# A change to a kernel

A Trainium2 kernel in Tile. Each change is traced through the code before it is run; then its result is given, and at the end why.

## The inputs

From the reference program:

~~~python
D_MODEL = 1024
BATCH = 1
SEQ = 1024
DEPTH = 2
DEC_BATCH = 1
DEC_SEQ = 32
PAST_LEN = 512
CHUNK = 64
N_EVEN = (DEPTH + 1) // 2
N_ODD = DEPTH // 2
PLE_DIM = 256
D_FF = -(-8 * D_MODEL // (3 * 256)) * 256
DEEPNORM_ALPHA = (2 * DEPTH) ** 0.25
DEEPNORM_BETA = (8 * DEPTH) ** -0.25
POOL_WIDTH = D_MODEL // 2
POOL_WINDOWS = (2, 4, 8, 16)
POOL_GROUP = POOL_WIDTH // len(POOL_WINDOWS)
POOL_HIST = max(POOL_WINDOWS) - 1
CONV_WIDTH = D_MODEL // 2
CONV_K = 3
EVEN_PROJ = POOL_WIDTH + 3 * CONV_WIDTH
SGU_WIDTH = D_MODEL // 2
SGU_BLOCK = 128
SGU_GROUPS = 4
SGU_GDIM = SGU_WIDTH // SGU_GROUPS
SSM_INNER = D_MODEL // 2
SSM_HEADDIM = 64
SSM_HEADS = SSM_INNER // SSM_HEADDIM
SSM_GROUPS = 2
SSM_STATE = 128
SSM_CONV_K = 4
SSM_XBC = SSM_INNER + 2 * SSM_GROUPS * SSM_STATE
ODD_PROJ = 2 * SGU_WIDTH + SSM_INNER + SSM_XBC + SSM_HEADS
MIX_WIDTH = D_MODEL
kernel_name = 'hybrid_pool_conv_sgu_ssd_stream_step'
_first_inputs = setup_inputs
~~~

The reference program's inputs, by name, type and shape:

~~~text
x_prompt: float32 [1, 1024, 1024]
x_sample: float32 [1, 32, 1024]
p_prompt: float32 [2, 1, 1024, 256]
p_sample: float32 [2, 1, 32, 256]
state_pool: float32 [1, 1, 15, 512]
state_conv: float32 [1, 1, 2, 512]
state_ssm_conv: float32 [1, 1, 3, 1024]
state_ssm: float32 [1, 1, 8, 64, 128]
w_in_even: float32 [1, 1024, 2048]
pool_mix_w: float32 [1, 4, 128, 128]
pool_scale: float32 [1, 512]
conv_w: float32 [1, 3, 512]
w_out_even: float32 [1, 1024, 1024]
w_in_odd: float32 [1, 1024, 2568]
sgu_w: float32 [1, 4, 128, 128]
sgu_b: float32 [1, 4, 128]
sgu_ln_g: float32 [1, 512]
sgu_ln_b: float32 [1, 512]
ssm_conv_w: float32 [1, 4, 1024]
ssm_conv_b: float32 [1, 1024]
ssm_dt_bias: float32 [1, 8]
ssm_a_log: float32 [1, 8]
ssm_d: float32 [1, 8]
ssm_norm_w: float32 [1, 512]
w_out_odd: float32 [1, 1024, 1024]
ln1_g: float32 [2, 1024]
ln1_b: float32 [2, 1024]
ln2_g: float32 [2, 1024]
ln2_b: float32 [2, 1024]
w_ff1: float32 [2, 1024, 2816]
w_ff3: float32 [2, 1024, 2816]
w_ff2: float32 [2, 2816, 1024]
w_ple: float32 [2, 256, 1024]
w_ple_gate: float32 [2, 1024, 1024]
~~~

## The kernel

This version passes the check below. Parts that the changes do not touch are left out, as marked.

~~~python
from contextlib import ExitStack
import numpy as np
import concourse.bass as bass
from concourse import mybir
F32 = mybir.dt.float32
F32R = mybir.dt.float32r
AF = mybir.ActivationFunctionType
ALU = mybir.AluOpType
PSUM = bass.MemoryType.PSUM
DRAM = bass.MemoryType.DRAM
P = 128
SEQ, DEC = 1024, 32
T = SEQ + DEC
D = 1024
KD = D // P
DFF = 2816
NF = DFF // P
NG = NF // 2
ALPHA = 4.0**0.25
EPS = 1e-5
CH = [(0, 384), (384, 384), (768, 288)]
TH = T // 2
WINDOWS = (2, 4, 8, 16)
DV = 520
UNIT = 2 * DV
# ... lines 26 to 31 stand in the diff
    if tt < 8:
        return 2, (tt - 6) * P, P
    return 2, 256, DEC
def col(ap, n):
    return ap.unsqueeze(2).to_broadcast([ap.shape[0], ap.shape[1], n])
# ... lines 37 to 43 stand in the diff
        self.rest = None
        return self.pool.tile([P, 2, T], F32R, tag="w", name=f"w{self.count}", bufs=4)
    def half(self):
        if self.rest is None:
            t = self.place()
            self.rest = t[:, :, TH:TH + 512]
# ... lines 50 to 58 stand in the diff
        self.count += 1
        return self.temps.tile([P, TH], F32, tag="bf", name=f"bf{self.count}", bufs=self.temp_bufs)[:, :n]
    def split(self, t, x):
        hi, lo = t[:, 0, :], t[:, 1, :]
        self.nc.scalar.activation(hi, x, AF.Copy)
        self.nc.vector.tensor_tensor(lo, x, hi.bitcast(F32), op=ALU.subtract)
        return hi, lo
    def sub(self, a, b, op=ALU.subtract):
        t = self.temp(a.shape[1])
        self.nc.vector.tensor_tensor(t, a, b, op=op)
        return t
    def _make(self, order):
        for kind, key, src in order:
            if kind == "steps":
                yield from src()
# ... lines 74 to 79 stand in the diff
                r0, r1 = (self.raw(v) for v in src)
                a11, a12, a21, a22 = (r[:, h * 512:(h + 1) * 512] for r in (r0, r1) for h in range(2))
                own = lambda x: (key, 1, self.split(self.half(), x))
                if kind != "sums":
                    yield own(a11)
                    yield own(a12)
                s1 = self.sub(a21, a22, ALU.add)
                s2 = self.sub(s1, a11)
                if kind == "own":
                    yield own(self.sub(a12, s2))
                    continue
                yield own(s2)
                if kind == "all":
                    yield own(s1)
                yield own(self.sub(a11, a21))
                if kind == "sums":
                    yield own(s1)
# ... lines 97 to 103 stand in the diff
                return
            self.made.append(item)
    def get(self, *keys):
        while len(self.made) < len(keys):
            self.made.append(next(self.items))
        out = []
        for key in keys:
            k, _, value = self.made.pop(0)
            assert k == key, (k, key)
# ... lines 113 to 119 stand in the diff
            order.append(("unit", (name, i), a[name][i]))
    for layer in range(2):
        if layer == 0:
            add("w_in0", 2, 3, 0, 1)
            for i in (0, 2):
                for j in range(3):
                    order.append(("all", ("conv", j, i), [a["w_in0"][4 + 3 * (i + k) + j] for k in range(2)]))
        else:
            for name, n in (("w_xbc", 8), ("w_dv", 4), ("w_u", 4), ("w_z", 4)):
                add(name, *range(n))
        add(f"w_out{layer}", *range(8))
        for f in range(2):
            add(f"w1_{layer}", f)
            add(f"w3_{layer}", f)
        def blocks(kind, g):
            for w in (1, 3):
                order.append((kind, (layer, w, g), [a[f"w{w}_{layer}"][2 * g + i] for i in range(2)]))
# ... lines 137 to 143 stand in the diff
        for _ in range(2):
            add(f"w_gate{layer}", *range(KD))
    return order
class Later(list):
    def __init__(self, kernel):
        super().__init__([None] * len(CH))
        self.kernel, self.pieces = kernel, [0] * len(CH)
    def __getitem__(self, c):
        while self.pieces[c] < KD // 2:
            self.kernel.step()
        return super().__getitem__(c)
class Kernel:
# ... lines 156 to 158 left out
    def defer(self, us, fn):
        self.deferred.append((self.pe_us + us, fn))
    def step(self):
        self.deferred.sort(key=lambda d: d[0])
        self.deferred.pop(0)[1]()
    def flush(self):
        while self.deferred:
            self.step()
    def passed(self, columns):
        self.pe_us += columns / 2400
        while self.deferred and min(d[0] for d in self.deferred) <= self.pe_us:
            self.step()
# ... lines 171 to 174 left out
        nc.tensor.matmul(ps, wh, xh, start=first, stop=False)
        nc.tensor.matmul(ps, wl, xh, start=False, stop=False)
        nc.tensor.matmul(ps, wh, xl, start=False, stop=last)
    def bank(self, tag="mm"):
        self.nbank = getattr(self, "nbank", 0) + 1
        return self.psum.tile([P, 512], F32, tag=tag, name=f"{tag}{self.nbank}", bufs=self.psum_bufs[tag])
    def feature_mm(self, w, x, c, kk=KD, sel=None, k0=0):
        n = CH[c][1]
        ps = self.bank()
        for k in range(kk):
            self.mm3(ps[:, :n], w, sel(k), x[c], k0 + k, 0, n, k == 0, k == kk - 1)
        self.passed(3 * kk * n)
        return ps
    @staticmethod
    def in_sel(k):
        return (slice(None), slice(k * P, (k + 1) * P))
    def build(self):
        nc, tc, a = self.nc, self.tc, self.a
        with ExitStack() as ctx:
# ... lines 194 to 200 stand in the diff
            self.mp = mp.enter_context(tc.tile_pool(name="mix0", bufs=1, reuse_waits="tile"))
            xraw = self.mp.tile([P, KD, T], F32, tag="yf", name="xraw")
            xin = a["xT"]
            (t0, n) = CH[0]
            nc.sync.dma_start(out=xraw[:, 0:2, t0:t0 + n], in_=xin[:, 0:2, t0:t0 + n])
            self.w.prefetch()
            for c, (t0, n) in enumerate(CH):
                for k in range(0 if c else 2, KD, 2):
                    nc.sync.dma_start(out=xraw[:, k:k + 2, t0:t0 + n], in_=xin[:, k:k + 2, t0:t0 + n])
            cst = const.tile([P, 3 * P + 64], F32, name="cst")
            nc.sync.dma_start(out=cst, in_=a["cst"])
            self.ident, self.tri, self.ones = (cst[:, i * P:(i + 1) * P] for i in range(3))
            self.inv = cst[:, 3 * P:3 * P + 64].rearrange("p (g t) -> p g t", g=4)
            prm = const.tile([P, 124], F32, name="prm")
            nc.sync.dma_start(out=prm, in_=a["prm"])
            self.ln = prm[:, 0:64].rearrange("p (l s m) -> p l s m", l=4, s=2)
            self.pscale = prm[:, 64:68]
            self.cw = prm[:, 68:80].rearrange("p (k m) -> p k m", k=3)
            self.scw = prm[:, 80:112].rearrange("p (k m) -> p k m", k=4)
            self.scb = prm[:, 112:120]
            self.nw = prm[:, 120:124]
            self.mhalf = const.tile([P, 8], F32, name="mhalf")
            nc.vector.memset(self.mhalf, -0.5)
            nc.vector.tensor_scalar(out=self.ones, in0=self.ones, scalar1=1.0 / D, scalar2=None, op0=ALU.mult)
            for c in range(3):
# ... lines 226 to 231 stand in the diff
                if layer == 0:
                    self.layer0_mixer(self.x, xraw)
                    mp.close()
                else:
                    self.layer1_mixer(self.x)
                with ExitStack() as stack:
                    self.hp = stack.enter_context(tc.tile_pool(name=f"h{layer}", bufs=1, reuse_waits="tile"))
# ... lines 239 to 249 stand in the diff
        self.xh, self.xl = (self.const.tile([P, KD, T], dtype, tag=f"x{q}", name=f"x{q}{name}", bufs=1) for q in "hl")
        self.x = [[x[:, :, t0:t0 + n] for x in (self.xh, self.xl)] for t0, n in CH]
    def split(self, x, ks, src):
        nc = self.nc
        nc.scalar.activation(x[0][:, ks, :], src, AF.Copy)
        nc.vector.tensor_tensor(x[1][:, ks, :], src, x[0][:, ks, :].bitcast(F32), op=ALU.subtract)
    def residual(self, c):
        t0, n = CH[c]
        self.nc.sync.dma_start(out=self.acc[c], in_=self.a["xT"][:, :, t0:t0 + n])
    def layer0_mixer(self, x, xraw):
        nc, tc, a, mp = self.nc, self.tc, self.a, self.mp
        with ExitStack() as ctx:
            self.psum = ctx.enter_context(
                tc.tile_pool(name="ps0", bufs=1, space=PSUM, reuse_waits="tile")
            )
            self.psum_bufs = {"ms": 2, "mm": 6, "q": 3}
# ... lines 266 to 270 left out
            t3 = mp.tile([P, 8, TH], F32R, name="t3mix")
            t12 = self.const.tile([P, 16, TH], F32R, tag="stream", name="t12mix", bufs=1)
            t1, t2, t3 = ([t[:, o:o + 4, :] for o in (b, b + 4)] for t, b in ((t12, 0), (t12, 8), (t3, 0)))
            lo, up, h1, h2 = slice(0, 4), slice(4, 8), slice(0, TH), slice(TH, T)
            b11, b21, b22, t4 = (
                [v[:, k, t] for v in (self.xh, self.xl)] for k, t in ((lo, h1), (up, h1), (up, h2), (lo, h2))
            )
            self.ops = {1: b11, 2: b21, 3: b22, 4: t4, 5: t1, 6: t2, 7: t3}
            with ExitStack() as stack:
                self.pooling(stack, x, xraw, wg, pool_out, (t1, t2, t3))
            nc.scalar.dma_start(out=a["o_pool"], in_=pool_out)
            with ExitStack() as stack:
                self.gated_conv(stack, conv_out, t2, t4, b21)
            nc.scalar.dma_start(out=a["o_conv"], in_=conv_out)
    def pooling(self, stack, x, xraw, wg, pool_out, sums):
        nc, tc, a, mp = self.nc, self.tc, self.a, self.mp
        W = 15 + SEQ + 15 + DEC
        pp = stack.enter_context(tc.tile_pool(name="pooling", bufs=1, reuse_waits="tile"))
        ps0, self.psum = self.psum, stack.enter_context(
            tc.tile_pool(name="ps0a", bufs=1, space=PSUM, reuse_waits="tile")
        )
        zeros = pp.tile([P, T], F32, tag="d", name="zeros", bufs=1)[:, :CH[0][1]]
        nc.vector.memset(zeros, 0.0)
        ps = self.bank()
        for _ in range(WARM):
            nc.tensor.matmul(ps[:, :CH[0][1]], zeros[:, :P], zeros, start=True, stop=True)
        yf = None
        for g0 in (2, 0):
            units = self.w.get(("w_in0", g0), ("w_in0", g0 + 1))
            if yf is None:
                self.block_sums(xraw, *sums)
            us = []
            for i in range(2):
# ... lines 304 to 306 left out
                us.append(u)
            for c, (t0, n) in enumerate(CH):
                for w, u in zip(units, us):
                    ps = self.feature_mm(w, x, c, sel=self.in_sel)
                    if c < 2:
                        nc.scalar.activation(u[:, 15 + t0:15 + t0 + n], ps[:, :n], AF.Copy)
                    else:
                        nc.scalar.activation(u[:, 15 + t0:15 + SEQ], ps[:, :SEQ - t0], AF.Copy)
                        nc.scalar.activation(u[:, 30 + SEQ:W], ps[:, SEQ - t0:n], AF.Copy)
            if yf is None:
                yf = self.yf = mp.tile([P, KD, T], F32, tag="yf", name="yf")
            for i, u in enumerate(us):
                g = g0 + i
                s, step = u, 1
                while step < WINDOWS[g]:
                    s2 = pp.tile([P, W], F32, tag="s", name=f"s{g}_{step}", bufs=2)
                    nc.vector.tensor_tensor(
                        s2[:, 2 * step - 1:W], s[:, 2 * step - 1:W], s[:, step - 1:W - step], op=ALU.add
                    )
                    s, step = s2, 2 * step
                d = pp.tile([P, T], F32, tag="d", name=f"d{g}", bufs=1)
                r = 1.0 / WINDOWS[g]
                for o, i0, n in ((0, 15, SEQ), (SEQ, 30 + SEQ, DEC)):
                    nc.vector.scalar_tensor_tensor(
                        out=d[:, o:o + n], in0=s[:, i0:i0 + n], scalar=r, in1=u[:, i0:i0 + n],
                        op0=ALU.mult, op1=ALU.subtract,
                    )
                nc.vector.tensor_tensor(d[:, 0:16], s[:, 15:31], self.inv[:, g, :], op=ALU.mult)
                nc.vector.tensor_tensor(d[:, 0:16], d[:, 0:16], u[:, 15:31], op=ALU.subtract)
                nc.scalar.activation(pool_out[:, g, 0:15], u[:, SEQ:SEQ + 15], AF.Copy)
                nc.scalar.activation(pool_out[:, g, 15:30], u[:, W - 15:W], AF.Copy)
                for t0, n in CH:
                    self.nbank += 1
                    ps = ps0.tile([P, 512], F32, tag="ms", name=f"ms{self.nbank}", bufs=2)
                    nc.tensor.matmul(ps[:, :n], wg[:, g, :], d[:, t0:t0 + n], start=True, stop=True)
                    nc.scalar.activation(yf[:, g, t0:t0 + n], ps[:, :n], AF.Copy, scale=self.pscale[:, g:g + 1])
    def gated_conv(self, stack, conv_out, t2, t4, b21):
        nc, tc, a, yf = self.nc, self.tc, self.a, self.yf
        cp = stack.enter_context(tc.tile_pool(name="conv0", bufs=1, reuse_waits="tile"))
        self.psum = stack.enter_context(tc.tile_pool(name="ps0b", bufs=1, space=PSUM, reuse_waits="tile"))
        d = cp.tile([P, 4, TH], F32, tag="chp", name="t4mix", bufs=1)
        sub = lambda o, x, y, op=ALU.subtract: nc.vector.tensor_tensor(o, x, y, op=op)
        sub(d, b21[0].bitcast(F32), t2[0].bitcast(F32))
        sub(d, d, b21[1].bitcast(F32), ALU.add)
        sub(d, d, t2[1].bitcast(F32))
        nc.scalar.activation(t4[0], d, AF.Copy)
        sub(t4[1], d, t4[0].bitcast(F32))
        def parts(ks, tok):
            for k in ks:
                self.split([v[:, :, tok] for v in (self.xh, self.xl)], slice(k, k + 2), yf[:, k:k + 2, tok])
        for i in (0, 2):
            tail = i == 2
            cs = cp.tile([P, 2, T], F32, tag="cs", name=f"cs{i}", bufs=1)
            self.quad(("conv", 0, i), cs, None, AF.Copy)
            chp = cp.tile([P, 2, 4 + T], F32, tag="chp", name=f"chp{i}", bufs=1)
# ... lines 362 to 364 left out
            self.quad(("conv", 1, i), chp[:, :, 2:2 + T], cs)
            nc.vector.tensor_copy(hist[:, :, 2:4], chp[:, :, 2 + SEQ:4 + SEQ])
            nc.scalar.activation(conv_out[:, i:i + 2, 0:2], chp[:, :, SEQ:SEQ + 2], AF.Copy)
            nc.scalar.activation(conv_out[:, i:i + 2, 2:4], chp[:, :, T:T + 2], AF.Copy)
            cv = cp.tile([P, 2, T], F32, tag="cs", name=f"cv{i}", bufs=1)
            for m in range(2):
                for o, src, n in ((0, chp, T), (SEQ, hist, 2)):
# ... lines 372 to 378 left out
            def free(p):
# ... lines 380 to 384 left out
                if p == 5:
                    self.stream = self.const.tile([P, KD, T], F32, tag="stream", name="stream", bufs=1)
# ... lines 387 to 395 left out
    def layer1_mixer(self, x):
        nc, tc, a = self.nc, self.tc, self.a
        W = 3 + SEQ + 3 + DEC
        with ExitStack() as ctx:
            mp = ctx.enter_context(tc.tile_pool(name="mix1", bufs=1, reuse_waits="tile"))
            self.psum = ctx.enter_context(
                tc.tile_pool(name="ps1", bufs=1, space=PSUM, reuse_waits="tile")
# ... lines 403 to 420 left out
            cp = tc.tile_pool(name="conv1", bufs=1, reuse_waits="tile")
# ... lines 422 to 459 left out
            self.sp = ctx.enter_context(tc.tile_pool(name="scan1", bufs=1, reuse_waits="tile"))
# ... lines 461 to 464 left out
            for (tt, c0), ps in self.token_mm("w_dv", x, DV, [(0, 264), (264, 256)]):
                _, _, L = tok_loc(tt)
# ... lines 467 to 518 left out
    def token_mm(self, name, x, width, parts):
# ... lines 520 to 522 left out
        def some(job, ps, ks):
            tt, c0, cols = job
            c, off, L = tok_loc(tt)
            for k in ks:
                hi, lo = units[k // 2]
                s = slice((k % 2) * width + c0, (k % 2) * width + c0 + cols)
                xh, xl = x[c][0][:, k, off:off + L], x[c][1][:, k, off:off + L]
                o = ps[:L, :cols]
                nc.tensor.matmul(o, xh, hi[:, s], start=k == 0, stop=False)
                nc.tensor.matmul(o, xh, lo[:, s], start=False, stop=False)
                nc.tensor.matmul(o, xl, hi[:, s], start=False, stop=k == KD - 1)
            self.passed(3 * len(ks) * cols)
        at = 0
        while at < len(jobs):
            n = 3 if at in (0, len(jobs) - 3) else 1
            split = 6 if at == 0 else 4 if n == 3 else KD
# ... lines 539 to 547 left out
    def softplus(self):
# ... lines 549 to 552 left out
        e, s, s2, q = t("sp_e"), t("sp_s"), t("sp_s2"), t("sp_q")
# ... lines 554 to 558 left out
        nc.vector.tensor_tensor(s2, s, s, op=ALU.mult)
# ... lines 560 to 574 left out
        ps = self.bank("ms")
# ... lines 576 to 582 left out
        ps = self.bank("ms")
# ... lines 584 to 594 left out
        def t(shape, tag, bufs=1):
# ... lines 596 to 637 left out
    def ssd_out(self, tt, eb, xdt, xend, xD, bt, dcy):
# ... lines 639 to 643 left out
        def t(shape, tag, bufs=1):
            return self.sp.tile([P, *shape], F32, tag=tag, name=f"{tag}_{tt}", bufs=bufs)
        yi = self.bank("ms")
# ... lines 647 to 655 left out
        if h0 is not None:
            yo = self.bank("ms")
# ... lines 658 to 665 left out
        sb = self.bank("ms")
# ... lines 667 to 673 left out
        if h0 is None:
# ... lines 675 to 684 left out
    def gate(self, tt, z):
        nc = self.nc
        _, _, L = tok_loc(tt)
        y, z = self.ys[tt][:L, :], z[:L, :]
        def t(shape, tag, bufs=1):
            return self.sp.tile([P, *shape], F32, tag=tag, name=f"{tag}_{tt}", bufs=bufs)
# ... lines 691 to 699 left out
        for g in range(2):
            s = slice(g * 256, (g + 1) * 256)
            nc.scalar.activation(y[:, s], y[:, s], AF.Copy, scale=r[:L, g:g + 1])
    def sgu(self, tt, v):
# ... lines 704 to 712 left out
        nc.vector.tensor_scalar(
            out=v, in0=v, scalar1=mv[:L, 0:1], scalar2=mv[:L, 1:2], op0=ALU.subtract, op1=ALU.mult
# ... lines 715 to 720 left out
    def sgu_out(self, tt, v):
        nc = self.nc
        c, off, L = tok_loc(tt)
        ps = self.bank("ms")
# ... lines 725 to 730 left out
    def tail(self, layer):
        nc, tc = self.nc, self.tc
        with ExitStack() as ctx:
            self.lp = ctx.enter_context(tc.tile_pool(name=f"lna{layer}", bufs=1, reuse_waits="tile"))
            self.psum = ctx.enter_context(
                tc.tile_pool(name=f"psa{layer}", bufs=1, space=PSUM, reuse_waits="tile")
            )
            self.psum_bufs = {"mm": 6, "ms": 2}
            for g in range(layer, 2):
                units = self.w.get(*[(f"w_out{layer}", 4 * g + i) for i in range(4)])
                x = self.down(units, self.x, [4 * g + k for k in range(4)], 4, g == 0, 2 * layer if g else None)
            h = self.pair("c", layer, 0)
            ws = [self.w.get((f"w1_{layer}", f), (f"w3_{layer}", f)) for f in range(2)]
            for c, (t0, n) in enumerate(CH):
                for f in range(2):
                    pa, pb = (self.feature_mm(w, x, c, sel=self.in_sel) for w in ws[f])
                    hc = h[:, f, t0:t0 + n]
                    nc.scalar.activation(hc, pa[:, :n], AF.Silu)
                    nc.vector.tensor_tensor(hc, hc, pb[:, :n], op=ALU.mult)
            self.flush()
            self.keep(layer, 0, h)
    def pair(self, tag, layer, g):
        return self.hp.tile([P, 2, T], F32, tag=tag, name=f"{tag}{layer}_{g}")
    def keep(self, layer, g, h):
        for f in range(2):
            self.nc.sync.dma_start(
                out=self.hidden[layer][:, f, :, g, :], in_=h[:, f, :].rearrange("p (a t) -> p a t", a=2)
            )
    def up(self, layer):
        nc = self.nc
        t1, t2, t3 = (
            [t[:, o:o + 4, :] for o in (0, 4)] for t in (self.area(f"t{i}", f"sum{layer}", F32R) for i in (1, 2, 3))
        )
        lo, up, h1, h2 = slice(0, 4), slice(4, 8), slice(0, TH), slice(TH, T)
        b11, b21, b22, t4 = (
            [x[:, k, t] for x in (self.xh, self.xl)] for k, t in ((lo, h1), (up, h1), (up, h2), (lo, h2))
# ... lines 767 to 772 stand in the diff
            p1 = self.product((layer, w, 1), 1)
            for m, t in ((0, 0), (1, 0), (0, 1)):
                self.copy(dst, (m, t), p1)
            self.add(dst, (0, 0), self.product((layer, w, 1), 2))
            self.add(dst, (0, 1), self.product((layer, w, 1), 3))
        for dst, w in ((s, 1), (h, 3)):
            p6 = self.product((layer, w, 1), 6)
            self.add(dst, (0, 1), p6)
            self.add(dst, (1, 0), p6)
            last(w - 1)
            self.add(dst, (1, 0), self.product((layer, w, 1), 7))
            last(w)
            p5 = self.product((layer, w, 1), 5)
            self.add(dst, (0, 1), p5)
            self.add(dst, (1, 1), p5, (1, 0))
        for dst, w in ((s, 1), (h, 3)):
            gate = s if w == 3 else None
            self.add(dst, (1, 0), self.product((layer, w, 1), 4))
            for at in ((1, 1), (0, 0), (0, 1), (1, 0)):
                self.act(dst, at, gate)
        self.keep(layer, 1, h)
# ... lines 794 to 805 stand in the diff
        w = self.w
        def split(parts, k, x):
            hi, lo = (p[:, k, :] for p in parts)
            self.nc.scalar.activation(hi, x, AF.Copy)
            self.nc.vector.tensor_tensor(lo, x, hi.bitcast(F32), op=ALU.subtract)
        b = [[st[:, i, t:t + TH] for i in (k, k + 4) for t in (0, TH)] for k in range(4)]
        for k, (b11, b12, b21, b22) in enumerate(b):
            x = w.sub(b22, b12)
            split(t3, k, x)
            split(t2, k, w.sub(x, b11, ALU.add))
        for k, (b11, b12, b21, b22) in enumerate(b):
            split(t1, k, w.sub(b12, b11))
        def last(k):
            b11, b12, b21, b22 = b[k]
            hi, lo = (v[:, k, :].bitcast(F32) for v in t2)
# ... lines 821 to 829 stand in the diff
                for a in range(2):
                    nc.tensor.matmul(
                        ps[:, a, :TH // 2], w[q][:, ks], x[r][:, k, a * TH // 2:(a + 1) * TH // 2],
# ... lines 833 to 839 stand in the diff
    @staticmethod
    def used(ps):
        return ps[:, :, :TH // 2]
    def copy(self, dst, at, ps):
        self.nc.scalar.activation(self.block(dst, *at), self.used(ps), AF.Copy)
    def add(self, dst, at, ps, src=None):
        self.nc.vector.tensor_tensor(
            self.block(dst, *at), self.block(dst, *(src or at)), self.used(ps), op=ALU.add
        )
    def act(self, dst, at, gate, func=AF.Silu, ps=None):
        nc, x = self.nc, self.block(dst, *at)
        src = x if ps is None else self.used(ps)
        if gate is not None:
            nc.vector.tensor_tensor(x, src, self.block(gate, *at), op=ALU.mult)
        elif ps is not None or func != AF.Copy:
            nc.scalar.activation(x, src, func)
    def quad(self, key, dst, gate, func=None, step=None):
        def made(i, ps=None):
            ps = self.product(key, i, ps)
            if step:
                step(i)
            return ps
        u = made(1)
        self.copy(dst, (0, 0), u)
        self.add(dst, (0, 0), made(2))
        self.act(dst, (0, 0), gate, func)
        made(6, u)
        self.copy(dst, (0, 1), u)
        v = made(5)
        self.copy(dst, (1, 1), v)
        made(7, u)
        self.add(dst, (1, 1), u)
        self.act(dst, (1, 1), gate, func)
        made(3, v)
        self.add(dst, (0, 1), v)
        self.act(dst, (0, 1), gate, func)
        made(4, u)
        self.act(dst, (1, 0), gate, func, u)
    def quads(self):
        self.nbank = getattr(self, "nbank", 0) + 1
        return self.psum.tile([P, 2, 512], F32, tag="q", name=f"q{self.nbank}", bufs=self.psum_bufs["q"])
    ORDER = (1, 7, 6, 4, 5, 2, 3)
    def begin(self, layer):
        tiles = self.tiles = {}
        tags = "t2", "t3", "t1"
# ... lines 885 to 899 left out
        self.places = {
            "b1": [row(2 * j) for j in range(NG)],
            "y": [row(2 * j + 1) for j in range(NG)],
            "b12": rows([("h", 0, 0, 4), ("l", 0, 0, 4), ("h", 4, 0, 2), ("l", 4, 0, 1)]),
            "b22": rows([("h", 4, 1, 4), ("l", 4, 1, 4), ("h", 0, 1, 2), ("l", 0, 1, 1)]),
# ... lines 905 to 908 left out
        w2, hd = self.a[f"w2_{layer}"], self.hidden[layer]
        weight = {"11": w2[0], "21": w2[1], "12": w2[2], "22": w2[3]}
        moving = {b: hd[:, int(b[1]) - 1, int(b[2]) - 1] for b in ("b11", "b12", "b21", "b22")}
        self.raws, queue = {}, []
        def load(due, at, name, src, j, n):
            def go():
                if at is None:
                    raw = self.w.raw(src[:, j:j + n, :].rearrange("p j m -> p (j m)"))
                    for i in range(n):
                        self.raws[name, j + i] = raw[:, i * 512:(i + 1) * 512]
                    return
                cols = src.shape[2]
                where = self.places[at][j:j + n]
                tile, row, tok = where[0]
                if n == 2 and where[1][0] == tile and where[1][2] == tok:
                    step = where[1][1] - row
                    out = find(tile)[:, row:row + step + 1:step, tok][:, :, :cols]
                    self.nc.sync.dma_start(out=out, in_=src[:, j:j + 2, :])
                else:
                    for i, (tile, row, tok) in enumerate(where):
                        self.nc.sync.dma_start(out=find(tile)[:, row, tok][:, :cols], in_=src[:, j + i, :])
            queue.append((due, go))
        for j in range(0, NG, 2):
            n, stage = min(2, NG - j), j // 4 + 1
            load(stage if j < NG - 1 else 4, "b1", "b11", moving["b11"], j, n)
            load(stage if j < NG - 1 else 4, "y", "11", weight["11"], j, n)
        for j in range(0, NG, 2):
            n = min(2, NG - j)
            load(10, "b22", "b22", moving["b22"], j, n)
            load(10, "b12", "b12", moving["b12"], j, n)
            load(10, "z", "21", weight["21"], j, n)
        for first, what in ((22, (None,)), (33, ("b1", None)), (55, ("y",))):
            for j in range(0, NG, 2):
                n = min(2, NG - j)
                for at in what:
                    name = {"b1": "b21", "y": "12", None: "22"}[at]
                    src = moving[name] if name[0] == "b" else weight[name]
                    load(10 + first + j - (5 if at is None else 10), at, name, src, j, n)
        self.queue = sorted(queue, key=lambda q: q[0])
# ... lines 948 to 950 left out
    def steps(self, layer):
        nc, w = self.nc, self.w
        def at(name, j):
# ... lines 954 to 956 left out
        def to(out, a, b, op=ALU.subtract):
            nc.vector.tensor_tensor(out, a, b, op=op)
            return out
        for i in self.ORDER:
            for j in range(NG):
                b1, b12, b22, y, z = (at(n, j) for n in ("b1", "b12", "b22", "y", "z"))
                place = w.place()
# ... lines 964 to 982 left out
    def final(self, layer):
# ... lines 984 to 992 left out
        for i in self.ORDER:
            ps = [self.quads() for _ in range(4)]
            groups = [(0, 1)] + [(j,) for j in range(2, NG - 2)] + [(NG - 2, NG - 1)]
            for js in groups:
                self.load(10 + self.step_no)
                self.step_no += len(js)
                ops = self.w.get(*[(layer, i, j) for j in js])
# ... lines 1000 to 1072 left out
    def evacuate(self, c, m, ps, first):
        nc, acc = self.nc, self.acc[c][:, m, :]
# ... lines 1075 to 1078 left out
    def ple(self, layer):
# ... lines 1080 to 1084 left out
    def embed(self, layer):
# ... lines 1086 to 1107 left out
        dst = self.spill if layer == 0 else a["o_y"]
# ... lines 1109 to 1147 left out
    def down(self, units, src, ks, kk, first, ln=None):
        mm = 8 // kk
        out = Later(self)
        for c, (t0, n) in enumerate(CH):
            S = None
            for ui, w in enumerate(units):
# ... lines 1154 to 1158 left out
                if ln is not None:
                    S = self.sums(ln, c, ui, S)
# ... lines 1161 to 1164 left out
    def sums(self, ln, c, i, S):
# ... lines 1166 to 1182 left out
    def norm(self, ln, c, S, acc, x, n, done, wait=LN_A, rows=None):
# ... lines 1184 to 1204 left out
        def first():
            ps, cut = average(S[0])
# ... lines 1207 to 1209 left out
        def second():
            ps, cut = average(S[1])
# ... lines 1212 to 1254 left out
def _layout(i):
# ... lines 1256 to 1263 left out
    order = [0, 1, 2, 3]
# ... lines 1265 to 1324 left out
    for name, shape in _OUTS.items():
# ... lines 1326 to 1338 left out
~~~

## The check

Each version is built for the chip and then run in the instruction-level simulator with its race detector on. The run must end, and the outputs must be finite and agree with the reference within bounds. A version can fail by a data race, a semaphore race, a deadlock, NaN or inf, wrong values, a read of memory that it has not written, or a refusal by the build. The simulator fills memory that was never written with NaN and refuses most reads of bytes that still belong to an earlier tile. Tile gives a tile its slot at its first write; tiles of one tag take their slots in the order in which the code first writes them, while other ready work may be reordered; a deadlock over slots is found when the kernel is built. The race detector takes semaphore waits and drains, with what follows from them, as order. Queue order serves between TensorE's matmuls and transposes, except in the row-tile case below; on another engine it does not order a compute instruction's write after an earlier compute instruction's read, whatever the distance. It also counts as data races, when nothing orders them, two engines on one PSUM bank and 32-partition quadrant, reads included; two matmuls from different row tiles of one tiling mode into one bank and quadrant; and two Pool instructions in which different Q7 cores both read or both write the same 16 partitions, the cores being counted from each operand's start partition. A wait on an engine's compute instruction covers its earlier compute instructions. Most reads of SBUF or PSUM bytes last written under another tensor's name are refused, padding included.

## Change 1, to the kernel above

~~~diff
--- before.py
+++ after.py
@@ -26,6 +26,7 @@
 LN_A, LN_B, LN_C, LN_D, LN_S = 4.0, 2.0, 2.0, 4.0, 1.0
 SSD_US, SGU_US = 6.0, 6.0
 WARM = 4
+INNER = (2, 4)
 def tok_loc(tt):
     if tt < 6:
         return tt // 3, (tt % 3) * P, P
@@ -37,7 +38,7 @@
 class Weights:
     AHEAD = 4
     def __init__(self, nc, pool, order):
-        self.nc, self.pool, self.count, self.rest = nc, pool, 0, None
+        self.nc, self.pool, self.count, self.rest, self.ahead = nc, pool, 0, None, self.AHEAD
         self.made, self.items, self.temps, self.temp_bufs = [], self._make(order), None, 5
     def place(self):
         self.count += 1
@@ -50,9 +51,11 @@
             return t[:, :, 0:512]
         t, self.rest = self.rest, None
         return t
+    def raw_place(self):
+        self.count += 1
+        return self.pool.tile([P, T], F32, tag="raw", name=f"raw{self.count}", bufs=2)
     def raw(self, src):
-        self.count += 1
-        raw = self.pool.tile([P, T], F32, tag="raw", name=f"raw{self.count}", bufs=2)[:, :src.shape[1]]
+        raw = self.raw_place()[:, :src.shape[1]]
         self.nc.sync.dma_start(out=raw, in_=src)
         return raw
     def temp(self, n):
@@ -74,6 +77,8 @@
             elif kind == "unit":
                 raw = self.raw(src)
                 yield key, 2, self.split(self.place()[:, :, :src.shape[1]], raw)
+            elif kind == "set":
+                yield from self._set(key, *src)
             elif kind == "22":
                 yield key, 1, self.split(self.half(), self.raw(src[1][:, 512:1024]))
             else:
@@ -97,7 +102,54 @@
                     continue
                 yield own(self.sub(a12, s2))
                 yield own(a22)
-    def prefetch(self, n=AHEAD):
+    def _set(self, key, src, order, inner):
+        r0, r1 = (self.raw(v) for v in src)
+        a11, a12, a21, a22 = (r[:, h * 512:(h + 1) * 512] for r in (r0, r1) for h in range(2))
+        sums = {}
+        for i in order:
+            if i == "in":
+                yield from self._inner(*inner)
+                continue
+            if callable(i):
+                i()
+                continue
+            if i == 5:
+                sums[5] = self.sub(a21, a22, ALU.add)
+            elif i == 6:
+                sums[6] = self.sub(sums[5], a11)
+            elif i == 3:
+                sums[3] = self.sub(a12, sums[6])
+            elif i == 7:
+                sums[7] = self.sub(a11, a21)
+            x = {1: a11, 2: a12, 4: a22}.get(i)
+            yield key + (i,), 1, self.split(self.half(), sums[i] if x is None else x)
+    def _inner(self, key, src):
+        nc, (raw, own), rest = self.nc, self.extra, self.rest
+        for i, v in enumerate(src):
+            nc.sync.dma_start(out=raw[:, i, :], in_=v)
+        a11, a12, a21, a22 = (raw[:, i, h * 256:(h + 1) * 256] for i in range(2) for h in range(2))
+        x, y = self.temp(512), self.temp(512)
+        s1, s2, s3, s4 = (v[:, h * 256:(h + 1) * 256] for v in (x, y) for h in range(2))
+        for out, a, b, op in (
+            (s1, a21, a22, ALU.add), (s2, s1, a11, ALU.subtract), (s3, a11, a21, ALU.subtract),
+            (s4, a12, s2, ALU.subtract),
+        ):
+            nc.vector.tensor_tensor(out, a, b, op=op)
+        def place():
+            return self.place()[:, :, 0:1024].rearrange("p q (i c) -> p q i c", i=2)
+        own = own if key[3] == INNER[0] else place()
+        self.split(own.rearrange("p q i c -> p q (i c)"), raw.rearrange("p i c -> p (i c)"))
+        sum_ = place()
+        for i, v in enumerate((x, y)):
+            self.split(sum_[:, :, i, :], v)
+        self.rest = rest
+        cut = lambda t, i, h: [t[:, q, i, h * 256:(h + 1) * 256] for q in range(2)]
+        yield key, 2, {
+            1: cut(own, 0, 0), 2: cut(own, 0, 1), 4: cut(own, 1, 1),
+            5: cut(sum_, 0, 0), 6: cut(sum_, 0, 1), 7: cut(sum_, 1, 0), 3: cut(sum_, 1, 1),
+        }
+    def prefetch(self, n=None):
+        n = self.ahead if n is None else n
         while sum(m[1] for m in self.made) < n:
             item = next(self.items, None)
             if item is None:
@@ -113,7 +165,21 @@
             out.append(value)
         self.prefetch()
         return out
-def plan(a, steps, ple):
+def levels(w, g):
+    j = 2 if w == 1 else 4
+    if j not in INNER or g == 2:
+        j = None
+    forms = [1, *(["in"] if j else [2] * (g == 2 or 2 not in INNER)), 5, 6, 3, 7]
+    if 2 not in INNER and "in" in forms:
+        forms.insert(1, 2)
+    if g == 2 or 4 not in INNER:
+        forms.append(4)
+    for i, at in ((2, (3, 2)), (4, (1, 3))):
+        if i in INNER and at == (w, g):
+            for n, f in enumerate((5, 6, 3, 7)):
+                forms.insert(forms.index(f) + 1, (i, n))
+    return j, forms
+def plan(a, steps, ple, inner):
     order = []
     def add(name, *ids):
         for i in ids:
@@ -137,7 +203,14 @@
         for kind in ("own", "sums", "22"):
             blocks(kind, 1)
         for g in range(2, NG):
-            blocks("all", g)
+            for w in (1, 3):
+                j, forms = levels(w, g)
+                src = None
+                if j:
+                    o = [a[f"w{v}_{layer}"][2 * g + (j == 4)][:, 512:1024] for v in (1, 3)]
+                    src = ("in", layer, g, j), o
+                forms = [i if i == "in" or type(i) is int else (lambda i=i, layer=layer: inner(layer, *i)) for i in forms]
+                order.append(("set", (layer, w, g), ([a[f"w{w}_{layer}"][2 * g + i] for i in range(2)], forms, src)))
         order.append(("steps", None, lambda layer=layer: steps(layer)))
         order.append(("steps", None, lambda layer=layer: ple(layer)))
         add(f"w_ple{layer}", 0, 1)
@@ -194,7 +267,7 @@
             const = ctx.enter_context(tc.tile_pool(name="const", bufs=1))
             dram = ctx.enter_context(tc.tile_pool(name="dram", bufs=1, space=DRAM))
             ring = ctx.enter_context(tc.tile_pool(name="ring", bufs=1, side="right"))
-            self.w = Weights(nc, ring, plan(a, self.steps, self.ple))
+            self.w = Weights(nc, ring, plan(a, self.steps, self.ple, self.inner))
             self.const = const
             self.operand("in")
             mp = ctx.enter_context(ExitStack())
@@ -226,6 +299,7 @@
                 for k in range(0, KD, 2):
                     self.split(self.x[c], slice(k, k + 2), xraw[:, k:k + 2, CH[c][0]:CH[c][0] + CH[c][1]])
             self.spill = dram.tile([P, KD, T], F32, name="spill")
+            self.resid = dram.tile([P, KD, T], F32, name="resid")
             self.acd = dram.tile([72, P], F32, name="acd")
             self.hidden = [dram.tile([P, 2, 2, NG, TH], F32, name=f"hidden{i}") for i in range(2)]
             for layer in range(2):
@@ -239,11 +313,13 @@
                     self.w.temps, self.w.temp_bufs = self.hp, 5
                     self.tail(layer)
                     self.tp = stack.enter_context(tc.tile_pool(name=f"t{layer}", bufs=1, reuse_waits="tile"))
+                    with tc.tile_pool(name=f"psu{layer}", bufs=1, space=PSUM, reuse_waits="tile") as self.psum:
+                        self.psum_bufs = {"q": 3, "ia": 1, "ib": 1}
+                        self.up(layer)
                     self.psum = stack.enter_context(
                         tc.tile_pool(name=f"psb{layer}", bufs=1, space=PSUM, reuse_waits="tile")
                     )
                     self.psum_bufs = {"q": 4}
-                    self.up(layer)
                     self.final(layer)
                     self.embed(layer)
     def operand(self, name, dtype=F32R):
@@ -767,6 +843,8 @@
         )
         self.ops = {1: b11, 2: b21, 3: b22, 4: t4, 5: t1, 6: t2, 7: t3}
         self.begin(layer)
+        for k in range(0, KD, 2):
+            nc.sync.dma_start(out=self.resid[:, k:k + 2, :], in_=self.stream[:, k:k + 2, :])
         last = self.block_sums(self.stream, t1, t2, t3, t4)
         s, h = self.pair("s", layer, 1), self.pair("c", layer, 1)
         for dst, w in ((s, 1), (h, 3)):
@@ -794,12 +872,141 @@
         def behind(p):
             for n in {6: (1,), 7: (2, 3)}.get(p, ()):
                 self.load(n)
+        self.inside, self.sh = {}, [self.pair(t, layer, "all") for t in "sc"]
         for g in range(2, NG):
-            s = self.pair("s", layer, g)
-            self.quad((layer, 1, g), s, None, AF.Silu)
-            h = self.pair("c", layer, g)
-            self.quad((layer, 3, g), h, s, step=behind if g == NG - 1 else None)
-            self.keep(layer, g, h)
+            for w in (1, 3):
+                self.mixed(layer, w, g, behind if (w, g) == (3, NG - 1) else None)
+        self.stream = self.const.tile([P, KD, T], F32, tag="stream", name=f"stream{layer}b", bufs=1)
+        self.acc = [self.stream[:, :, t0:t0 + n] for t0, n in CH]
+        for k in range(0, KD, 2):
+            nc.sync.dma_start(out=self.stream[:, k:k + 2, :], in_=self.resid[:, k:k + 2, :])
+    def inner(self, layer, i, step):
+        nc, w, q, x = self.nc, self.w, TH // 2, self.ops[i]
+        if not self.inside:
+            t = self.inner_sums = self.const.tile([P, 32, q], F32R, tag="stream", name=f"inner{layer}", bufs=1)
+            raw = self.tp.tile([P, 1024], F32, tag="rawx", name=f"rawx{layer}", bufs=1)
+            own = t[:, 24:32, :].rearrange("p (q b) t -> p q (b t)", q=2)[:, :, 0:1024]
+            w.extra = raw.rearrange("p (i c) -> p i c", i=2), own.rearrange("p q (i c) -> p q i c", i=2)
+        if step == 0:
+            n, t = INNER.index(i), self.inner_sums
+            t1, t2, t3 = (
+                [t[:, 12 * n + 4 * j + 2 * r:12 * n + 4 * j + 2 * r + 2, :] for r in range(2)] for j in range(3)
+            )
+            own = [[v[:, k:k + 2, h * q:(h + 1) * q] for v in x] for k in (0, 2) for h in range(2)]
+            self.inside[i] = {1: own[0], 2: own[2], 3: own[3], 4: own[1], 5: t1, 6: t2, 7: t3}
+        of = self.inside[i]
+        b11, b12, b21, b22, t1, t2, t3 = (of[n] for n in (1, 4, 2, 3, 5, 6, 7))
+        out, terms = (
+            (t3, (b22, b12, ALU.subtract)), (t2, (t3, b11, ALU.add)), (t1, (b12, b11, ALU.subtract)),
+            (b12, (b21, t2, ALU.subtract)),
+        )[step]
+        u, v, op = terms
+        s = w.temp(TH).rearrange("p (k t) -> p k t", k=2)
+        nc.vector.tensor_tensor(s, u[0].bitcast(F32), v[0].bitcast(F32), op=op)
+        nc.vector.tensor_tensor(s, s, u[1].bitcast(F32), op=ALU.add)
+        nc.vector.tensor_tensor(s, s, v[1].bitcast(F32), op=op)
+        nc.scalar.activation(out[0], s, AF.Copy)
+        nc.vector.tensor_tensor(out[1], s, out[0].bitcast(F32), op=ALU.subtract)
+    def mixed(self, layer, w, g, behind):
+        dst, (s, h) = self.sh[w == 3], self.sh
+        gate, func = (None, AF.Silu) if w == 1 else (s, AF.Copy)
+        j, forms = levels(w, g)
+        todo = iter(self.within(layer, j, g)) if j else iter(())
+        two, four = 2 not in forms, 4 not in forms
+        def made(i, ps=None):
+            if behind:
+                self.w.ahead = min(self.w.AHEAD, len(forms) - 1 - forms.index(i)) if i in (5, 6) else self.w.AHEAD
+            (v,) = self.w.get((layer, w, g, i))
+            ps, add = (self.quads(), False) if ps is None else (ps, True)
+            self.blocks(ps, v, self.ops[i], add)
+            if behind:
+                behind(i)
+            return ps
+        def some():
+            next(todo, None)
+        def finish(at, ps=None):
+            self.act(dst, at, gate, func, ps)
+            if w == 3:
+                self.keep_block(layer, g, at)
+        u = made(1)
+        if two and w == 3:
+            self.add(dst, (0, 0), u)
+            finish((0, 0))
+        else:
+            self.copy(dst, (0, 0), u)
+        if not two:
+            self.add(dst, (0, 0), made(2))
+            finish((0, 0))
+        some()
+        v = made(5)
+        self.copy(dst, (1, 1), v)
+        some()
+        made(6, u)
+        self.copy(dst, (0, 1), u)
+        some()
+        made(3, v)
+        self.add(dst, (0, 1), v)
+        finish((0, 1))
+        some()
+        if j:
+            self.act(s, {2: (0, 0), 4: (1, 0)}[j], None)
+        made(7, u)
+        self.add(dst, (1, 1), u)
+        finish((1, 1))
+        if not four:
+            made(4, u)
+            finish((1, 0), u)
+        elif w == 1:
+            self.copy(dst, (1, 0), u)
+        else:
+            self.add(dst, (1, 0), u)
+            finish((1, 0))
+    def within(self, layer, j, g):
+        nc, q, d, x = self.nc, TH // 2, self.sh, self.inside[j]
+        m, t = {2: (0, 0), 4: (1, 0)}[j]
+        (w,) = self.w.get(("in", layer, g, j))
+        def bank(tag):
+            return self.bank(tag)[:, :q]
+        def one(ps, i, add):
+            for k in range(2):
+                for c, (p, r) in enumerate(((0, 0), (1, 0), (0, 1))):
+                    nc.tensor.matmul(
+                        ps, w[i][p][:, k * P:(k + 1) * P], x[i][r][:, k, :],
+                        start=not add and k == 0 and c == 0, stop=k == 1 and c == 2, skip_group_check=add,
+                    )
+            self.passed(6 * q)
+        def to(a, b, ps, new=False):
+            o = d[a][:, m, t * TH + b * q:t * TH + (b + 1) * q]
+            if new:
+                nc.scalar.activation(o, ps, AF.Copy)
+            else:
+                nc.vector.tensor_tensor(o, o, ps, op=ALU.add)
+        u = bank("ia")
+        one(u, 1, False)
+        to(0, 0, u)
+        v = bank("ib")
+        one(v, 2, False)
+        to(0, 0, v)
+        yield
+        v = bank("ib")
+        one(v, 5, False)
+        to(1, 1, v, True)
+        one(u, 6, True)
+        to(0, 1, u)
+        yield
+        one(v, 3, True)
+        to(0, 1, v)
+        one(u, 7, True)
+        to(1, 1, u)
+        yield
+        one(u, 4, True)
+        to(1, 0, u, True)
+        yield
+    def keep_block(self, layer, g, at):
+        m, t = at
+        self.nc.sync.dma_start(
+            out=self.hidden[layer][:, m, t, g, :], in_=self.sh[1][:, m, t * TH:(t + 1) * TH]
+        )
     def area(self, tag, name, dtype=F32):
         return self.tp.tile([P, 8, TH], dtype, tag=tag, name=f"{tag}{name}", bufs=1)
     def block_sums(self, st, t1, t2, t3, t4=None):
@@ -821,9 +1028,12 @@
             split(t4, k, w.sub(w.sub(b21, hi), lo))
         return last
     def product(self, key, i, ps=None):
-        nc, x = self.nc, self.ops[i]
         (w,), add = self.w.get(key), ps is not None
         ps = ps if add else self.quads()
+        self.blocks(ps, w, self.ops[i], add)
+        return ps
+    def blocks(self, ps, w, x, add):
+        nc = self.nc
         for k in range(4):
             ks = slice(k * P, (k + 1) * P)
             for j, (q, r) in enumerate(((0, 0), (1, 0), (0, 1))):
@@ -833,7 +1043,6 @@
                         start=not add and k == 0 and j == 0, stop=k == 3 and j == 2, skip_group_check=add,
                     )
         self.passed(12 * TH)
-        return ps
     @staticmethod
     def block(dst, m, t):
         return dst[:, m, t * TH:(t + 1) * TH].rearrange("p (a t) -> p a t", a=2)
~~~

### Trace

1. Hunks in order.
 - `INNER = (2, 4)`: outer products computed by a second block level.
 - `Weights`: `ahead`, `raw_place`, kind `"set"`, `_set`, `_inner`. Touches tags `w` (4), `raw` (2), `bf` (5), and `self.extra`.
 - `levels`/`plan`: order of forms, with callables inside it.
 - `resid`: a DRAM tile [P, 8, 1056].
 - `build`: pool `psu` with q 3, ia 1, ib 1, closed before `psb`.
 - `up`: saves the stream to `resid`, shares `self.sh`, calls `mixed`, reloads the stream.
 - `inner`, `mixed`, `within`, `keep_block`: tags `stream`, `rawx`, ia, ib.
 - `product` is divided into `product` and `blocks`.

2. Forms by hand. `levels(1,2)` gives [1,2,5,6,3,7,4]. `levels(3,2)` gives the same with (2,0)..(2,3) after 5, 6, 3, 7. `levels(1,3)` has j=2: [1,in,5,6,3,7] with (4,0)..(4,3) inserted. `levels(3,3)` has j=4: [1,in,5,6,3,7]. `mixed` gets 1, then 2 or "in" (the first `some()`), then 5, 6, 3, 7, then 4. Keys `(layer,w,g,i)` and `("in",layer,g,j)` match, so the assertion in `get` holds.

3. Does `inner` step 3 overwrite an operand still needed? It writes `b12`, a quarter of `ops[2]` inside `xh`/`xl`. Outer product 2 is last used in (3,2). At `get(2)` of that set the prefetch makes 5, 6, 3, 7 and stops at 4 units; the callable after 7 has not run. At `get(5)` item 4 is needed and (2,3) runs, after the product 2 matmuls were traced. For `ops[4]`: `get` of (3,2,4) prefetches 1, in (2 units), 5; (4,3) runs at `get` of (1,3,5), after that product. Tile sees a write after traced reads and orders it.

4. Does `inner` replace the stream while `last` still reads it? `last(0)`..`last(3)` are all called in the group 1 part. The first callable sits in (3,2), reachable only once (1,2) is being consumed. The `resid` DMAs precede as well. The `inner` tile is 32*264*4 = 33792 bytes, equal to 8*1056*4. Rows used: 12n+4j+2r reaches 23; `own` takes 24..31, giving 2 x 1056 cut to 1024. The last reader is `within` at g=10; the new `stream{layer}b` is written after it in code and is filled whole from `resid`, k 0 to 7. `flush()` ran in `tail`, so the printed deferred work with old `acc` views is gone.

5. Algebra of the inner level. Rows are w1 and w3, columns are k 0-1 and 2-3, tokens halves of 264. `own` lists b11, b12, b21, b22 and the map is 1:b11, 2:b21, 3:b22, 4:b12 (later b21-t2). Weights: s1 = a21+a22, s2 = s1-a11, s3 = a11-a21, s4 = a12-s2, keyed 5, 6, 7, 3. `within`: C11 = p1+p2; C12 = p1+p6+p5+p3; C22 = p5+p1+p6+p7; C21 = p1+p6+p7+p4. The four `some()` calls run all four portions. The raw source is `[:, 512:1024]` of 2g for a12 and 2g+1 for a22, as outer products 2 and 4 need.

6. Is each output block written before it is added to? In w=1 (j=2): `copy(dst,(0,0),u)` fills s, then `to(0,*)` adds; h (0,0) is made by `new=True` for both halves; Silu on s (0,0) follows the fourth portion. In w=1, `copy(dst,(1,0),u)` leaves p1+p6+p7 in s. In w=3 (j=4) `to(0,*)` completes s (1,0), Silu follows, h (1,0) is new, `add(dst,(1,0),u)` and the gate finish it. The (0,0) gate uses s (0,0) already activated. `keep_block` writes the same elements of `hidden` as `keep`. Reuse of `self.sh` between groups is a tracked write after DMA reads.

7. PSUM: 3*2 + 1 + 1 = 8 banks, the full 16 KiB per partition. In `within` `start` is set only at the first matmul of a new u or v; `one(u,6,True)` adds on set bits. The Trainium skill's PSUM page says `first_mm` clears a whole bank by quadrant; ia and ib hold one group each, so no neighbour is cleared. A second `ib` tile waits for `to(0,0,v)`. DVE, ACT and PE on one bank are serialized by the tracker.

8. Could the `w` ring lock up? For (3,3) with a free start: A(1,5), B own, C sum, D(6,3), E(7,next). E needs A, whose products 1 and 5 depend on nothing later. With the other parity, 5' starts F after B', C'; F takes a slot whose items precede it, and 3',7' takes the slot of E (7,1'), consumed earlier. `_inner` saves and restores `rest`, so a half tile is neither lost nor overwritten. The `raw` tag holds two tiles per set and `_inner` uses `rawx` instead. In `bf`, sums 5 is live to sums 6, sums 6 to sums 3, with one callable temporary between; 5 slots suffice.

9. End of the last set: may `steps` read rows before their load? For (3,10), forms have 6 entries: `ahead` is 3 at 5 and 2 at 6, exactly the remaining items, so no step item is made before `behind(6)` calls `load(1)`. At `get("in")` 5, 6, 3, 7 fill the 4 units. At 3 and 7 at most four unit-cost items j 0..3 are made; stage 1 is j//4+1 = 1, j 0..3. The cost per step item and the row mapping are left out; a greater cost only makes fewer. The DMA into t2 must wait for product 6 by the slot release, and those into t3 and t1 for 7 and 5.

10. Operands: `inner` writes F32R with ACT and DVE in SBUF; matmul slices are [P,128] by [P,264]; partitions always start at 0. `cut` gives 256 columns, k*128 stays inside. `split` on `[:,0,:]` of `sum_` takes 512 columns. `_inner` is first called at (1,3), after `self.extra` was set at (3,2).

11. SBUF space. Known during `up`: x 67584, stream 33792, constants 2336, `w` 33792, `raw` 8448, `hp` 16896 + 10560, t1..t3 50688 = 224096; plus `rawx` 4096 = 228192, against 229376 active. The total already exceeds the 208 KiB left after the descriptor scratch that the Trainium skill's SBUF page describes, so that full reserve evidently is not taken here. The remainder to 229376 is 1184 bytes, and further tags of these pools may stand in left-out lines. Open, without a printed line that breaks it.

12. Ranking: nothing certain was found. The riskiest new access is the in-place write of `b12` in `x`, closed by the prefetch count of step 3; the remaining doubt is the space total. The forecast is that the version should pass.

Verdict before the run: it passes the check (chance of passing: 77 in 100).

### Result

The version passed the check. It also gave the right result on a Trainium2 chip.

## Why change 1 passed

A near version read memory that it had not written, or went out of bounds:

~~~text
RuntimeError: Attempt to read data for sbuf tensor t2down0_7684 (id: 439) accessed memory that's potentially conflicting with
  - t2sum0_3227 (line 1008, 
~~~

From that version to this one:

~~~diff
--- before.py
+++ after.py
@@ -136,6 +136,9 @@
         ):
             nc.vector.tensor_tensor(out, a, b, op=op)
+        def place():
+            return self.place()[:, :, 0:1024].rearrange("p q (i c) -> p q i c", i=2)
+        own = own if key[3] == INNER[0] else place()
         self.split(own.rearrange("p q i c -> p q (i c)"), raw.rearrange("p i c -> p (i c)"))
-        sum_ = self.place()[:, :, 0:1024].rearrange("p q (i c) -> p q i c", i=2)
+        sum_ = place()
         for i, v in enumerate((x, y)):
             self.split(sum_[:, :, i, :], v)
@@ -206,5 +209,5 @@
                 if j:
                     o = [a[f"w{v}_{layer}"][2 * g + (j == 4)][:, 512:1024] for v in (1, 3)]
-                    src = ("in", layer, g), o
+                    src = ("in", layer, g, j), o
                 forms = [i if i == "in" or type(i) is int else (lambda i=i, layer=layer: inner(layer, *i)) for i in forms]
                 order.append(("set", (layer, w, g), ([a[f"w{w}_{layer}"][2 * g + i] for i in range(2)], forms, src)))
@@ -912,4 +915,6 @@
         two, four = 2 not in forms, 4 not in forms
         def made(i, ps=None):
+            if behind:
+                self.w.ahead = min(self.w.AHEAD, len(forms) - 1 - forms.index(i)) if i in (5, 6) else self.w.AHEAD
             (v,) = self.w.get((layer, w, g, i))
             ps, add = (self.quads(), False) if ps is None else (ps, True)
@@ -937,7 +942,5 @@
         self.copy(dst, (1, 1), v)
         some()
-        self.w.ahead -= behind is not None
         made(6, u)
-        self.w.ahead += behind is not None
         self.copy(dst, (0, 1), u)
         some()
@@ -962,5 +965,5 @@
         nc, q, d, x = self.nc, TH // 2, self.sh, self.inside[j]
         m, t = {2: (0, 0), 4: (1, 0)}[j]
-        (w,) = self.w.get(("in", layer, g))
+        (w,) = self.w.get(("in", layer, g, j))
         def bank(tag):
             return self.bank(tag)[:, :q]
~~~

The place that could most easily break is the end of the last set, `(layer, 3, 10)`. Its printed forms are `[1, "in", 5, 6, 3, 7]`. After them come the `steps` items, which read rows that reach `t2` only when `behind(6)` calls `self.load(1)`, after product 6 is traced.

`get` ends with `self.prefetch()`, which makes items until `ahead` units are held. At `get` of 5 only 6, 3 and 7 remain, 3 units; at 6 only 3 and 7, 2 units. The line `self.w.ahead = min(self.w.AHEAD, len(forms) - 1 - forms.index(i)) if i in (5, 6) else self.w.AHEAD` gives 3 and 2, so no step item is made too early. At 3 and 7 the limit is 4 again, and items 0 to 3 at most are made, which stage 1 loads.

The near version kept 4 at `get` of 5 and 3 at 6 (`self.w.ahead -= behind is not None`), so the first step item was made during `get` of 5. Its message, a read of `t2down0_7684` where `t2sum0_3227` still lies, fits that read; the pair follows from the count. The deciding rule is the check's refusal to read bytes of an earlier tile, shown by the message.

The trace in hindsight. Step 9 decided it: "`ahead` is 3 at 5 and 2 at 6, exactly the remaining items" recounts correctly and names the read that the near version made too early. Step 12 ranks the `b12` write first, but the near run failed at the place of step 9. The pass settles the space doubt of step 11 (228192 of 229376 bytes known) and the left-out cost and row mapping in step 9; both had rested on left-out lines.

To carry over. When a change shortens the run of items before a consumer that is prefetched, count at each `get` how many items remain against the prefetch depth, and check that the load for the first following item has been traced before that item is made.
